# A change to a kernel

A Trainium2 kernel in raw Bass. Each change is traced through the code before it is run; then its result is given, and at the end why.

## The inputs

From the reference program:

~~~python
D_MODEL = 1024
BATCH = 1
SEQ = 512
DEPTH = 2
ATT_WIDTH = D_MODEL // 2
ATT_DIM = 64
ATT_HEADS = ATT_WIDTH // ATT_DIM
ATT_KV_HEADS = 2
KV_WIDTH = ATT_KV_HEADS * ATT_DIM
ROPE_DIM = ATT_DIM // 4
ROPE_THETA = 500000.0
CMP_BLOCK = 32
CMP_STRIDE = 16
SEL_BLOCK = 64
SEL_TOPK = 16
WINDOW = 512
Q_BLOCK = 128
FORCE_BONUS = 1.0e4
M_WIDTH = D_MODEL - ATT_WIDTH
M_HEADS = 4
M_DIM = M_WIDTH // M_HEADS
M_CHUNK = 64
M_CONV = 4
D_FF = ((8 * D_MODEL // 3 + 127) // 128) * 128
FFN_CONV = 3
RMS_EPS = 1e-6
IN_SIZES = (ATT_WIDTH, KV_WIDTH, KV_WIDTH, KV_WIDTH, KV_WIDTH, KV_WIDTH, KV_WIDTH,
            3 * ATT_HEADS, 2 * M_WIDTH, M_WIDTH, 2 * M_HEADS, M_WIDTH)
IN_COLS = sum(IN_SIZES)
kernel_name = 'hybrid_nsa_mlstm_convffn_adaln'
_drawn_inputs = setup_inputs
def setup_inputs(seed: int = 0) -> dict:
    key = jax.random.key(seed)
    ks = jax.random.split(key, 24)
    n = jax.random.normal
    L_ = DEPTH
    x = n(ks[0], (BATCH, SEQ, D_MODEL), jnp.float32)
    c = n(ks[1], (BATCH, D_MODEL), jnp.float32)
    offset = jax.random.randint(ks[2], (BATCH, 1), 0, 4096, dtype=jnp.int32)
    positions = offset + jnp.arange(SEQ, dtype=jnp.int32)[None, :]
    f_bias = jnp.linspace(3.0, 6.0, M_HEADS, dtype=jnp.float32)[None, :] + 0.1 * n(ks[3], (L_, M_HEADS))
    i_bias = 0.1 * n(ks[4], (L_, M_HEADS))
    return {
        'x': x,
        'c': c,
        'positions': positions,
        'norm1_g': 1.0 + 0.05 * n(ks[5], (L_, D_MODEL)),
        'norm2_g': 1.0 + 0.05 * n(ks[6], (L_, D_MODEL)),
        'ada_w': n(ks[7], (L_, D_MODEL, 6 * D_MODEL)) * (0.5 * D_MODEL ** -0.5),
        'ada_b': 0.02 * n(ks[8], (L_, 6 * D_MODEL)),
        'w_in': n(ks[9], (L_, D_MODEL, IN_COLS)) * D_MODEL ** -0.5,
        'cmp_pos': 0.1 * n(ks[10], (L_, 2, CMP_BLOCK, ATT_DIM)),
        'cmp_w1': n(ks[11], (L_, 2, CMP_BLOCK * ATT_DIM, ATT_DIM)) * (CMP_BLOCK * ATT_DIM) ** -0.5,
        'cmp_w2': n(ks[12], (L_, 2, ATT_DIM, ATT_DIM)) * ATT_DIM ** -0.5,
        'att_norm_g': 1.0 + 0.05 * n(ks[13], (L_, ATT_WIDTH)),
        'm_conv_w': n(ks[14], (L_, M_CONV, 2 * M_WIDTH)) * M_CONV ** -0.5,
        'm_conv_b': 0.02 * n(ks[15], (L_, 2 * M_WIDTH)),
        'm_gate_b': jnp.concatenate([i_bias, f_bias], axis=-1),
        'm_norm_g': 1.0 + 0.05 * n(ks[16], (L_, M_WIDTH)),
        'w_out': n(ks[17], (L_, D_MODEL, D_MODEL)) * D_MODEL ** -0.5,
        'ffn_up': n(ks[18], (L_, D_MODEL, 2 * D_FF)) * D_MODEL ** -0.5,
        'ffn_conv_w': n(ks[19], (L_, FFN_CONV, D_FF)) * FFN_CONV ** -0.5,
        'ffn_conv_b': 0.02 * n(ks[20], (L_, D_FF)),
        'ffn_down': n(ks[21], (L_, D_FF, D_MODEL)) * D_FF ** -0.5,
        'final_g': 1.0 + 0.05 * n(ks[22], (D_MODEL,)),
    }
def setup_inputs(seed=0):
    import zlib
    import numpy as np
    out = dict(_drawn_inputs(seed))
    spreads = {}
    factors = {'norm2_g': 2.8, 'att_norm_g': 3.295, 'm_conv_b': 8.0, 'm_norm_g': 3.756, 'ffn_conv_b': 8.0}
    for name, (base, spread) in spreads.items():
        noise = np.random.default_rng([zlib.crc32(name.encode()), seed]).standard_normal(out[name].shape)
        drawn = base * np.exp(spread * noise) if base else spread * noise
        out[name] = __import__('jax').numpy.asarray(drawn.astype(out[name].dtype))
    for name, factor in factors.items():
        out[name] = (out[name] * factor).astype(out[name].dtype)
    return out
~~~

## The kernel

This version passes the check below. Parts that the changes do not touch are left out, as marked.

~~~python
from contextlib import ExitStack
import numpy as np
import concourse.bass as bass
from concourse import mybir
dt = mybir.dt
F32, F32R, BF16 = dt.float32, dt.float32r, dt.bfloat16
ALU = mybir.AluOpType
ACT = mybir.ActivationFunctionType
AX = mybir.AxisListType
P = 128
D = 1024
T = 512
L = 2
KD = D // P
TT = T // P
F = 2816
KF = F // P
NH, DH, NG = 8, 64, 2
R = NH // NG
MH, MD = 4, 128
MC, FC = 4, 3
HALF = 8
CB, CS = 32, 16
# ... lines 24 to 31 left out
PARS = [("ada_b", 48), ("norm1_g", KD), ("norm2_g", KD), ("m_conv_w", 4 * KD), ("cmp_pos", CB),
        ("ffn_conv_b", KF), ("m_conv_b", KD), ("ffn_conv_w", 3 * KF), ("att_norm_g", KD // 2),
        ("m_norm_g", KD // 2)]
AB, N1, N2, MW, CP, FB, MB, FW, MG = (sum(n for _, n in PARS[:i]) for i in range(9))
NPAR = sum(n for _, n in PARS)
U_QKV, U_MV, U_MO, U_MQK, U_OUT, U_UP, U_DOWN, UNITS = 0, 6, 8, 10, 14, 18, 40, 52
SLOT = 2048
RAW, HI = 3, 2
AUNITS = 24
ARING = 4
EARLY = 8
# ... lines 43 to 48 left out
T_BANK = (4, 5, 7, 6)
NW = NH * TT
BH = 2
NB = NH // BH
# ... lines 53 to 59 stand in the diff
    before = [v for v in range(u) if slot_of(v) == slot_of(u)]
    return before[-1] + 1 if before else max(v for v in range(UNITS) if slot_of(v) == slot_of(u)) - UNITS + 1
def build(nc, x, c, positions, norm1_g, norm2_g, ada_w, ada_b, w_in, cmp_pos, cmp_w1, cmp_w2,
# ... lines 63 to 65 left out
    with ctx:
        cursor = [16512]
        def place(name, shape, dtype=F32, at=None):
            size = int(np.prod(shape[1:])) * (2 if dtype == BF16 else 4)
            if at is None:
# ... lines 71 to 87 left out
        asum = place("asum", [P, 2, T], at=hm_at)
# ... lines 89 to 100 left out
        par = place("par", [P, NPAR])
        cact = place("cact", [P, KD])
        mod = place("mod", [P, 48])
        am = place("am", [P, 2, KD])
# ... lines 105 to 109 left out
        a_raw = place("a_raw", [P, 2, SLOT])
# ... lines 111 to 134 left out
        a_slot = [a_raw[:, 0, :], a_raw[:, 1, :], a_mix[:, 0, :], a_mix[:, 1, :]]
# ... lines 136 to 144 left out
        gif = mix.place("gif", [P, TT, NGATE + 2 * MH])
        asum0 = place("asum0", [P, 2, T], at=mixt_at - 8256)
# ... lines 147 to 152 stand in the diff
        pos_i = place("pos_i", [P, TT], dt.int32, at=late + 4096)
        ang = place("ang", [P, TT, HALF], at=late + 4096 + 64)
# ... lines 155 to 182 left out
        psum = ctx.enter_context(nc.psum_tensor("psum", [P, 8, T], F32))
        bank = [psum[:, i, :] for i in range(8)]
        def sem(name):
            return ctx.enter_context(nc.semaphore(name))
# ... lines 187 to 192 stand in the diff
        s_const, s_ang, s_sin = sem("s_const"), sem("s_ang"), sem("s_sin")
        s_prT, s_pall, s_cact, s_xT = sem("s_prT"), sem("s_pall"), sem("s_cact"), sem("s_xT")
        s_hi, s_lo, s_used = sem("s_hi"), sem("s_lo"), sem("s_used")
        s_half = sem("s_half")
        s_aused, s_mod = sem("s_aused"), sem("s_mod")
        s_sqa, s_ss, s_ms, s_rt, s_dg, s_rb = (sem(n) for n in (
            "s_sqa", "s_ss", "s_ms", "s_rt", "s_dg", "s_rb"))
        s_sql = sem("s_sql")
        s_hm, s_hhi, s_hlo = sem("s_hm"), sem("s_hhi"), sem("s_hlo")
        s_proj = sem("s_proj")
        s_qev, s_pev, s_mvev, s_moev = (sem(n) for n in ("s_qev", "s_pev", "s_mvev", "s_moev"))
        s_vone = sem("s_vone")
        s_cv1, s_cv2, s_cv3 = sem("s_cv1"), sem("s_cv2"), sem("s_cv3")
        s_craw = sem("s_craw")
        s_rope = sem("s_rope")
        s_ift, s_ib, s_ln, s_rows, s_col, s_acol = (sem(n) for n in
                                                    ("s_ift", "s_ib", "s_ln", "s_rows", "s_col", "s_acol"))
        s_tp, s_thi, s_tev = sem("s_tp"), sem("s_thi"), sem("s_tev")
        s_hid, s_hids, s_cmp, s_cmpev = sem("s_hid"), sem("s_hids"), sem("s_cmp"), sem("s_cmpev")
        s_cS, s_csub, s_cexp, s_cT, s_cTev, s_cO, s_cev = (sem(n) for n in (
            "s_cS", "s_csub", "s_cexp", "s_cT", "s_cTev", "s_cO", "s_cev"))
        s_gat = sem("s_gat")
        s_S, s_nm, s_ST, s_exp, s_PV = (sem(n) for n in ("s_S", "s_nm", "s_ST", "s_exp", "s_PV"))
        s_nr, s_nrow = sem("s_nr"), sem("s_nrow")
        s_qm0, s_qm = sem("s_qm0"), sem("s_qm")
        s_oev, s_oT = sem("s_oev"), sem("s_oT")
        s_gated, s_comb, s_asq = sem("s_gated"), sem("s_comb"), sem("s_asq")
        s_mS, s_mW, s_mWS = sem("s_mS"), sem("s_mW"), sem("s_mWS")
        s_mO, s_mev = sem("s_mO"), sem("s_mev")
        s_rt2, s_mixa, s_mixm = sem("s_rt2"), sem("s_mixa"), sem("s_mixm")
        s_mT, s_mhi, s_mlo = sem("s_mT"), sem("s_mhi"), sem("s_mlo")
        s_xu = sem("s_xu")
        s_y1, s_y2, s_z, s_fv, s_fhi, s_flo = (sem(n) for n in (
            "s_y1", "s_y2", "s_z", "s_fv", "s_fhi", "s_flo"))
        s_fin, s_yT, s_yev = sem("s_fin"), sem("s_yT"), sem("s_yev")
        block = ctx.enter_context(nc.Block())
        def pair(i):
            return bank[2 * i], bank[2 * i + 1]
# ... lines 231 to 234 left out
        BESIDE, AHEAD = (0, 2, 3, 5, 7, 8, 8, 8, 8), (1, 0, 1, 1, 1, 0, 0, 0)
        def beside(z):
            b, i = z // BW + 1, z % BW
            return range(b * BW + BESIDE[i], b * BW + BESIDE[i + 1]) if b < NB else range(0)
# ... lines 239 to 272 left out
        def _(sp):
            for t in range(TT):
                sp.dma_start(xtok[:, t, :], x[0, t * P:(t + 1) * P, :]).then_inc(s_x, 16)
            sp.dma_start(gate_b[:], m_gate_b.rearrange("l (t h) -> h l t", t=2),
                         allow_slow_non_contiguous=True).then_inc(s_pos, 16)
            sp.wait_ge(s_par, 16 * len(loads))
            for i in range(EARLY):
                sp.dma_start(a_early[i].rearrange("p (k n) -> p k n", k=KD // 2),
                             ada_w.rearrange("l (k p) n -> l p k n", p=P)
                             [0, :, i % 2 * 4:i % 2 * 4 + 4, i // 2 * T:(i // 2 + 1) * T]).then_inc(s_e[i], 16)
            def load(l, u, parts):
                parts = list(parts)
                sp.wait_ge(s_used, l * UNITS + slot_need(u) + CREDIT)
                for dst, src in parts:
                    sp.dma_start(dst, src).then_inc(s_w[slot_of(u)], 16)
            def slot(u, k, n):
                return w_raw[:, slot_of(u), 0:k * n].rearrange("p (k n) -> p k n", k=k)
            def load_rows(l, u, w, col, n):
                half = (u % 2) * 4
                src = w.rearrange("l (k p) n -> l p k n", p=P)
                for i in range(2):
                    yield (slot(u, 4, n)[:, 2 * i:2 * i + 2, :],
                           src[l, :, half + 2 * i:half + 2 * i + 2, col:col + n])
            def load_cols(l, u, w, col, k0, k1):
                src = w.rearrange("l (k p) n -> l p k n", p=P)
                mid = (k1 - k0) // 2
                for a, b in ((0, mid), (mid, k1 - k0)):
                    yield slot(u, k1 - k0, 256)[:, a:b, :], src[l, :, k0 + a:k0 + b, col:col + 256]
# ... lines 301 to 314 stand in the diff
                elif u < 6:
                    half = (u % 2) * 4
                    src = w_in.rearrange("l (k p) n -> l p k n", p=P)
                    dst = slot(u, 4, 288)
                    load(l, u, [(dst[:, :, 0:280], src[l, :, half:half + 4, 1024:1304]),
                                (dst[:, :, 280:288], src[l, :, half:half + 4, C_IF:C_IF + 8])])
                elif u < U_MQK:
                    load(l, u, load_rows(l, u, w_in, C_MV if u < U_MO else C_MO, 512))
                else:
                    load(l, u, load_cols(l, u, w_in, C_MQK + (u - U_MQK) * 256, 0, KD))
            def load_up(l, u, j):
                src = ffn_up.rearrange("l (k p) n -> l p k n", p=P)
                dst = w_raw[:, slot_of(u), :].rearrange("p (k n) -> p k n", k=KD)
# ... lines 328 to 359 stand in the diff
                             otok[:, :, c8 * P:(c8 + 1) * P]).then_inc(s_out, 16)
            sp.wait_ge(s_out, 16 * KD)
        @block.gpsimd
        def _(pool):
# ... lines 364 to 416 left out
            for l in range(L):
# ... lines 418 to 433 left out
                for h in range(NH):
# ... lines 435 to 441 left out
                    if h >= 1:
                        pool.wait_ge(s_asq, l * NH + h)
                    g.tensor_tensor(sqb[:], o3, o3, ALU.mult).then_inc(s_comb, 1)
# ... lines 445 to 451 left out
                def hidden_low(l, f):
                    pool.wait_ge(s_fhi, l * KF + f + 1)
# ... lines 454 to 473 left out
        def _(act):
# ... lines 475 to 477 left out
            for i, row, src in sorted(loads, key=lambda x: -x[0]):
                act.dma_start(prow[row:row + src.shape[0], i, :], src).then_inc(s_par, 16)
# ... lines 480 to 491 left out
            def last_squares(first, norm, late=None):
                for i in range(2):
                    act.wait_ge(s_xu, first + KD - 1 + i)
                    if late is not None and i == 0:
                        act.wait_ge(s_ag, late)
                    if i == 0:
                        act.wait_ge(s_ss, norm)
                    s.activation(hm[:, i, :], xT[:, KD - 2 + i, :], ACT.Square).then_inc(s_sql, 1)
            def sqrt_table():
                s.activation(tiny[:], eps[:], ACT.Sqrt)
            def high(l, u, n=SLOT):
                r = slot_of(u)
                before = sum(slot_of(v) == r for v in range(u))
                per = sum(slot_of(v) == r for v in range(UNITS))
                act.wait_ge(s_w[r], l * (32 * per) + 32 * (before + 1))
# ... lines 507 to 518 left out
            def norm_high(chunks, shift, l, u):
                for c8 in range(KD):
# ... lines 521 to 523 left out
                    s.activation(h_hi[:, c8, :], hm[:, c8 % 3, :], ACT.Identity,
                                 bias=mod[:, shift + c8:shift + c8 + 1]).then_inc(s_hhi, 1)
# ... lines 526 to 535 left out
            for l in range(L):
                norm_root(2 * l)
                norm_high(2 * KD * l, 0, l, 1)
                def conv_first(c8):
                    s.activation(mqk[:, c8, :], bank[c8 % 4], ACT.Identity, bias=par[:, MB + c8:MB + c8 + 1],
                                 scale=par[:, MW + 3 * KD + c8:MW + 3 * KD + c8 + 1]).then_inc(s_cv1, 1)
# ... lines 542 to 553 left out
                for u in range(U_OUT):
# ... lines 555 to 566 left out
                    if u == U_MQK + 3:
                        act.wait_ge(s_col, l + 1)
                        cols = bank[6][:, 0:2 * TT * MH].rearrange("p (i t h) -> p i t h", i=2, t=TT)
                        s.activation(acol[:, 0], cols[:, 0], ACT.Copy)
                        s.activation(acol[:, 1], cols[:, 1], ACT.Exp, scale=-1.0).then_inc(s_acol, 1)
# ... lines 572 to 615 left out
                def evacuate(h):
                    act.wait_ge(s_PV, l * NW + TT * h + TT)
# ... lines 618 to 620 left out
                for z in range(NW):
# ... lines 622 to 631 left out
                    act.wait_ge(s_ST, l * NW + z + 1)
                    if z >= 2:
                        act.wait_ge(s_PV, l * NW + z - 1)
# ... lines 635 to 637 left out
                def mixer_high(c8):
                    act.wait_ge(s_mT, l * KD + c8 + 1)
                    s.activation(h_hi[:, c8, :], bank[c8 % 4], ACT.Copy,
                                 scale=par[:, MG + c8:MG + c8 + 1]).then_inc(s_mhi, 1)
                for h in range(MH + 1):
                    if h < MH:
                        for j in range(TT):
                            z = h * TT + j
                            n = (TT - j) * P
                            act.wait_ge(s_mS, l * 16 + z + 1)
                            if z >= 3:
                                act.wait_ge(s_mWS, l * 16 + z - 2)
                            s.activation(mw[:, z % 3, 0:n], pair(z % 3)[1][:, 0:n], ACT.Exp,
                                         bias=acol[:, 0, j, h:h + 1]).then_inc(s_mW, 1)
                    if h == 1:
                        act.wait_ge(s_asq, l * NH + NH)
# ... lines 654 to 667 left out
                for c8 in range(KD // 2, KD):
                    mixer_high(c8)
# ... lines 670 to 676 stand in the diff
                    unit_used(act, l, U_UP + f)
                    a_ps = pair(f % 3)[0]
                    s.activation(fy[:, f % 2, :], a_ps, ACT.Identity, bias=par[:, FB + f:FB + f + 1],
                                 scale=par[:, FW + 2 * KF + f:FW + 2 * KF + f + 1]).then_inc(s_y1, 1)
                    act.wait_ge(s_y2, l * KF + f + 1)
                    s.activation(fy[:, f % 2, :], fy[:, f % 2, :], ACT.Silu).then_inc(s_z, 1)
                    act.wait_ge(s_fv, l * KF + f + 1 + CREDIT)
                    s.activation(hid_hi[:, f, :], ft[:, f % 2, :], ACT.Copy).then_inc(s_fhi, 1)
                for f in range(KF):
                    high(l, U_UP + 2 + f, n=width(U_UP + 2 + f))
                    hidden_step(l, f)
                for u in range(U_DOWN + 2, UNITS):
                    high(l, u, n=width(u))
# ... lines 690 to 696 stand in the diff
                s.activation(otok[:, :, c8 * P:(c8 + 1) * P],
                             bank[c8 % 4].rearrange("p (t n) -> p t n", t=TT), ACT.Copy).then_inc(s_yev, 1)
        @block.vector
        def _(dve):
# ... lines 701 to 710 left out
            v.tensor_tensor(ang[:], posf[:].unsqueeze(2).broadcast_to([P, TT, HALF]),
                            invf[:].unsqueeze(1).broadcast_to([P, TT, HALF]), ALU.mult)
            dve.drain()
            MAGIC = 12582912.0
            v.tensor_scalar(angn[:], ang[:], float(1 / (2 * np.pi)), MAGIC, ALU.mult, ALU.add)
            dve.drain()
            v.tensor_scalar(angn[:], angn[:], MAGIC, None, ALU.subtract)
            for step in (C1, C2, C3):
                dve.drain()
                v.scalar_tensor_tensor(out=ang[:], in0=angn[:], scalar=-step, in1=ang[:], op0=ALU.mult, op1=ALU.add)
# ... lines 721 to 734 left out
            def rstd(n):
                dve.wait_ge(s_ss, n + 1)
                v.tensor_reduce(out=ms[:], in_=bank[7][:, 0:3 * TT].rearrange("p (s t) -> p t s", t=TT),
                                axis=AX.X, op=ALU.add).then_inc(s_ms, 1)
# ... lines 739 to 741 left out
                v.tensor_tensor(diag[:], ident[:].unsqueeze(1).broadcast_to([P, TT, P]),
                                ms[:].unsqueeze(2).broadcast_to([P, TT, P]), ALU.mult).then_inc(s_dg, 1)
                dve.wait_ge(s_rb, n + 1)
            def norm(l, n, chunks, which):
                rstd(n)
                shift = (0, 24)[which]
                for c8 in range(KD + 1):
                    if c8 < KD:
                        if c8 >= 3:
                            dve.wait_ge(s_hlo, chunks + c8 - 2)
                        v.scalar_tensor_tensor(out=hm[:, c8 % 3, :], in0=xT[:, c8, :],
                                               scalar=am[:, which, c8:c8 + 1], in1=bank[7],
                                               op0=ALU.mult, op1=ALU.mult).then_inc(s_hm, 1)
                    if c8 >= 1:
                        b = c8 - 1
                        dve.wait_ge(s_hhi, chunks + b + 1)
                        v.scalar_tensor_tensor(out=h_lo[:, b, :], in0=hm[:, b % 3, :],
# ... lines 759 to 771 stand in the diff
                        unit_used(dve, l, U_OUT + q if gate == 16 else U_DOWN + 3 * q + 2)
                    for e in range(2):
                        c8 = 2 * q + e
                        if c8 == KD - 1:
                            unit_used(dve, l, U_OUT + 3 if gate == 16 else UNITS - 1)
                        ps = (pair((q + 2) % 3) if gate == 16 else pair((q + 1) % 3))[e]
                        v.scalar_tensor_tensor(out=xT[:, c8, :], in0=ps, scalar=mod[:, gate + c8:gate + c8 + 1],
                                               in1=xT[:, c8, :], op0=ALU.mult, op1=ALU.add).then_inc(s_xu, 1)
            def multiply(j, src, sums):
                cols, dst = src.rearrange("p (k n) -> p k n", k=KD // 2), sums[:, j // 2 % 2, :]
                for kk in range(KD // 2):
                    k = j % 2 * (KD // 2) + kk
                    if k == 0:
                        last = v.tensor_scalar(dst, cols[:, kk, :], cact[:, k:k + 1], None, ALU.mult)
                    else:
                        last = v.scalar_tensor_tensor(out=dst, in0=cols[:, kk, :], scalar=cact[:, k:k + 1], in1=dst,
                                                      op0=ALU.mult, op1=ALU.add)
                    if kk == KD // 2 - 1:
                        last.then_inc(s_aused, 1)
                    if k < KD - 1:
# ... lines 792 to 808 stand in the diff
                for name, n in PARS:
                    at0 = l * step_of[name] + where[name]
# ... lines 811 to 821 stand in the diff
                if j % 2 == 0 and j >= 6:
                    dve.wait_ge(s_ag, j // 2 - 1)
                dve.wait_ge(s_e[j], 16)
                multiply(j, a_early[j], asum0)
# ... lines 826 to 843 stand in the diff
                        doubled(J_X, t, ps[:, 0:128])
                        doubled(J_X + 2, t, ps[:, 128:256])
# ... lines 846 to 860 left out
                v.tensor_tensor(rt[:, 0], x1, sinb, ALU.mult)
                v.tensor_tensor(rt[:, 1], x2, sinb, ALU.mult)
                dve.drain()
                v.tensor_tensor(x1, x1, cosb, ALU.mult)
                v.tensor_tensor(x2, x2, cosb, ALU.mult)
                dve.drain()
# ... lines 867 to 884 stand in the diff
                v.tensor_scalar(fb[:], bank[7][0:MH, :], gate_b[:, bass.ds(l, 1), 1:2].rearrange("h a b -> h (a b)"),
                                None, ALU.add)
                dve.drain()
                v.scalar_tensor_tensor(out=fe[:], in0=fb[:], scalar=-1.0, in1=fb[:], op0=ALU.mult, op1=ALU.max)
                dve.drain().then_inc(s_ib, 1)
                for n in range(4):
                    dve.wait_ge(s_tp, l * NJ + n + 1)
                    for half in range(2):
                        p0, p1 = half * DH, (half + 1) * DH
                        src = bank[T_BANK[n]][p0:p1, :].rearrange("p (n c s) -> p n c s", s=2, c=CS // 2)
                        for ab in range(2):
                            col = CP + n // 2 * CS + ab * (CS // 2)
                            last = v.tensor_tensor(
                                xab[p0:p1, n, ab, :].rearrange("p (n c) -> p n c", c=CS // 2), src[:, :, :, half],
                                par[p0:p1, col:col + CS // 2].unsqueeze(1).broadcast_to([DH, NCP, CS // 2]),
                                ALU.add)
# ... lines 901 to 908 left out
                for h in range(NH):
                    dve.wait_ge(s_thi, l * (NJ - 4) + 4 + h + 1)
                    low = qk[DH:P, h, :]
                    v.scalar_tensor_tensor(out=low, in0=bank[T_BANK[h % 4]][DH:P, :], scalar=DH ** -0.5,
                                           in1=low.bitcast(F32), op0=ALU.mult, op1=ALU.subtract).then_inc(s_tev, 1)
# ... lines 914 to 987 left out
                def maxima(w):
                    h, t = w // TT, w % TT
                    b, n = score_bank(w), (t + 1) * P
                    dve.wait_ge(s_S, l * NW + w + 1)
# ... lines 992 to 1007 left out
                def squares(h):
                    dve.wait_ge(s_comb, l * NH + h + 1)
                    v.tensor_reduce(out=ssq[:, :, h], in_=sqb[:], axis=AX.X, op=ALU.add).then_inc(s_asq, 1)
# ... lines 1011 to 1019 left out
                def mixer_low(c8):
                    dve.wait_ge(s_mhi, l * KD + c8 + 1)
                    v.scalar_tensor_tensor(out=h_lo[:, c8, :], in0=bank[c8 % 4],
                                           scalar=par[:, MG + c8:MG + c8 + 1], in1=h_hi[:, c8, :].bitcast(F32),
                                           op0=ALU.mult, op1=ALU.subtract).then_inc(s_mlo, 1)
# ... lines 1025 to 1042 left out
                for h in range(MH):
                    for j in range(TT):
# ... lines 1045 to 1048 left out
                        v.scalar_tensor_tensor(out=mws[:, h % 2, W_OFF[j]:W_OFF[j] + n],
                                               in0=pair(z % 3)[0][:, 0:n], scalar=MSCALE, in1=mw[:, z % 3, 0:n],
                                               op0=ALU.mult, op1=ALU.mult).then_inc(s_mWS, 1)
# ... lines 1052 to 1058 left out
                    if h == 1:
# ... lines 1060 to 1062 left out
                        for t in range(TT):
                            o3 = mixt[:, t, 0:T].rearrange("p (h d) -> p h d", h=NH)
                            last = v.tensor_tensor(o3, o3, ssq2[:, t, 0:NH].unsqueeze(2).broadcast_to([P, NH, DH]),
                                                   ALU.mult)
# ... lines 1067 to 1073 left out
                for h in range(MH):
                    o3 = mixt[:, :, T + h * MD:T + (h + 1) * MD]
                    v.tensor_tensor(o3, o3, ssq2[:, :, NH + h:NH + h + 1].broadcast_to([P, TT, MD]), ALU.mult)\
# ... lines 1077 to 1083 stand in the diff
                    y = fy[:, f % 2, :]
                    dve.wait_ge(s_y1, l * KF + f + 1)
                    v.scalar_tensor_tensor(out=y[:, 1:T], in0=a_ps[:, 0:T - 1],
                                           scalar=par[:, FW + KF + f:FW + KF + f + 1], in1=y[:, 1:T],
                                           op0=ALU.mult, op1=ALU.add)
                    dve.drain()
                    v.scalar_tensor_tensor(out=y[:, 2:T], in0=a_ps[:, 0:T - 2],
                                           scalar=par[:, FW + f:FW + f + 1], in1=y[:, 2:T],
                                           op0=ALU.mult, op1=ALU.add).then_inc(s_y2, 1)
                    dve.wait_ge(s_z, l * KF + f + 1)
                    dve.wait_ge(s_flo, l * KF + f - 1 + CREDIT)
# ... lines 1095 to 1103 stand in the diff
                    dve.wait_ge(s_yT, c8 - 2)
                v.scalar_tensor_tensor(out=hm[:, c8 % 3, :], in0=xT[:, c8, :],
                                       scalar=par_all[:, FROW // P, FROW % P + c8:FROW % P + c8 + 1], in1=bank[7],
                                       op0=ALU.mult, op1=ALU.mult).then_inc(s_fin, 1)
        @block.tensor
        def _(pe):
# ... lines 1110 to 1118 left out
            for c8 in range(KD):
                if c8 >= 6:
                    pe.wait_ge(s_xu, c8 - 5)
                for t in range(TT):
# ... lines 1123 to 1130 stand in the diff
                             start=True, stop=True)
                last.then_inc(s_ag, 1)
# ... lines 1133 to 1192 left out
            def column_unit(u, banks, nk, rhs, first, last, ready=None, between=None):
                for kk in range(nk):
                    if ready is not None:
                        ready(kk)
                    for e in range(2):
                        at = kk * 256 + e * P
                        hi, lo = rhs(kk)
                        ins = three(banks[e], w_hi[:, u % HI, at:at + P], w_lo[:, slot_of(u), at:at + P], hi, lo,
                                    first and kk == 0, last and kk == nk - 1)
                    if kk == nk - 1:
                        ins.then_inc(s_used, 1)
                    if between is not None:
                        between(kk)
# ... lines 1206 to 1218 left out
            def h_of(k):
                return h_hi[:, k, :], h_lo[:, k, :]
            pe.wait_ge(s_cact, 1)
            for i in range(4):
                for k in range(KD):
                    if i == 0 and k % 4 == 0:
                        pe.wait_ge(s_e[k // 4], 16)
                    at = k % 4 * T + i * P
                    last = m(bank[6][:, i:i + 1], a_early[k // 4][:, at:at + P], cact[:, k:k + 1],
                             start=(k == 0), stop=(k == KD - 1))
# ... lines 1229 to 1246 stand in the diff
                def transpose_chunk(n):
                    j = (J_X + n, J_K + n - 4, n - 8, n - 8)[n // 4]
                    if n == 0:
                        pe.wait_ge(s_rope, l + 1)
# ... lines 1251 to 1257 stand in the diff
                        last = nc.tensor.transpose(bank[T_BANK[n % 4]][:, t * P:(t + 1) * P], tok[:, j, t, :],
                                                   ident[:])
# ... lines 1260 to 1316 left out
                def scores(w, after_head=None):
# ... lines 1318 to 1322 left out
                    elif after_head is not None:
                        pe.wait_ge(s_gated, l * NH + after_head + 1)
                    elif w >= BW:
                        if w == BW:
                            pe.wait_ge(s_nrow, l * NB + 1)
                        pe.wait_ge(s_nm, l * NW + w)
                    elif w >= 2:
                        pe.wait_ge(s_nm, l * NW + w - 1)
# ... lines 1331 to 1336 left out
                def max_rows(b):
                    pe.wait_ge(s_nm, l * NW + (b + 1) * BW)
                    for h in range(BH):
                        for t in range(TT):
                            last = m(bank[6 + h][DH:DH + 2, t * P:(t + 1) * P], nmx[:, b, t, h, :], ident[:],
                                     start=True, stop=True)
# ... lines 1343 to 1349 stand in the diff
                def beside_mo2(kk):
                    for n in range(5 + 3 * kk, min(8 + 3 * kk, NJ)):
                        transpose_chunk(n)
                def beside_mqk(i, kk):
# ... lines 1354 to 1359 left out
                    elif i == 1:
# ... lines 1361 to 1365 left out
                    elif i == 2:
# ... lines 1367 to 1393 left out
                def key_scores(z):
# ... lines 1395 to 1405 left out
                    if z >= 2:
                        pe.wait_ge(s_exp, l * NW + z - 1)
# ... lines 1408 to 1414 left out
                    last.then_inc(s_ST, 1)
                def values(z):
                    h, kb = z // TT, z % TT
                    pe.wait_ge(s_exp, l * NW + z + 1)
                    if kb == 0:
                        if h == 0:
                            pe.wait_ge(s_nm, l * NW + BW)
# ... lines 1422 to 1428 left out
                def outputs(h):
                    pe.wait_ge(s_oev, l * NH + h + 1)
                    z = TT * (h + 1)
                    if z < NW and len(beside(z)):
                        pe.wait_ge(s_nm, l * NW + done_beside(z))
# ... lines 1434 to 1445 left out
                for z in range(NW):
                    ahead = AHEAD[z % BW]
# ... lines 1448 to 1459 left out
                def sources(z):
# ... lines 1461 to 1467 left out
                    m(bc[:, 0:P], identb[:], triT[:], start=False, stop=True).then_inc(s_mS, 1)
# ... lines 1469 to 1491 left out
                def mixed_chunk(c8):
                    if c8 >= 4:
                        pe.wait_ge(s_mixm, l * MH + c8 - 3)
# ... lines 1495 to 1502 left out
                for q in range(4):
                    u = U_OUT + q
# ... lines 1505 to 1507 left out
                    def mixed(kk):
                        if kk == KD // 2:
                            for c8 in range(KD // 2, KD):
                                mixed_chunk(c8)
                        pe.wait_ge(s_mlo, l * KD + kk + 1)
# ... lines 1513 to 1519 stand in the diff
                    pe.wait_ge(s_fv, l * KF + f - 2 + CREDIT)
                    for kk in range(KD):
                        if f == 0:
                            pe.wait_ge(s_hhi, l * 2 * KD + KD + kk + 1)
                            for e in range(2):
                                at = kk * 256 + e * P
                                ps = pair(f % 3)[e]
# ... lines 1527 to 1529 left out
                            for e in range(2):
                                at = kk * 256 + e * P
                                last = m(pair(f % 3)[e], w_hi[:, f % HI, at:at + P], h_lo[:, kk, :],
                                         start=False, stop=kk == KD - 1)
                        else:
                            for e in range(2):
                                at = kk * 256 + e * P
                                last = three(pair(f % 3)[e], w_hi[:, f % HI, at:at + P],
                                             w_lo[:, f % RAW, at:at + P], h_hi[:, kk, :], h_lo[:, kk, :],
                                             kk == 0, kk == KD - 1)
# ... lines 1540 to 1550 stand in the diff
                    if d % 3 == 0:
                        if q < 3:
                            pe.wait_ge(s_fv, l * KF + 20 + q + CREDIT)
                        else:
                            pe.wait_ge(s_xu, 2 * KD + 2 * KD * l + 2)
                    def made(kk):
                        pe.wait_ge(s_flo, l * KF + k0 + kk + 1 + CREDIT)
                    def hidden(kk):
                        return hid_hi[:, k0 + kk, :], hid_lo[:, k0 + kk, :]
                    if u == UNITS - 1:
                        last_unit(u, pair((q + 1) % 3), k1 - k0, hidden, False, 2 * l + 2)
                    else:
                        column_unit(u, pair((q + 1) % 3), k1 - k0, hidden, d % 3 == 0, d % 3 == 2,
                                    made if q == 0 else None)
            spread(2 * L)
# ... lines 1566 to 1589 left out
~~~

## The check

Each version is built for the chip and then run in the instruction-level simulator with its race detector on. The run must end, and the outputs must be finite and agree with the reference within bounds. A version can fail by a data race, a semaphore race, a deadlock, NaN or inf, wrong values, a read of memory that it has not written, or a refusal by the build. The simulator fills memory that was never written with NaN and refuses most reads of bytes that still belong to an earlier tile.

## Change 1, to the kernel above

~~~diff
--- before.py
+++ after.py
@@ -53,7 +53,10 @@
 BW = BH * TT
 W_OFF = [0, 512, 896, 1152]
 W_ALL = 1280
-NEXT_AT = {20: 0, 21: 1, 22: 2, 23: 3, 24: 4, 26: 5, 28: 6, 30: 7}
+AIN = 12
+AOUT = 20
+NEXT = 2 * AUNITS - AOUT
+NEXT_LOAD = {n: n + 2 for n in range(1, 22)} | {22: 24, 23: 25, 24: 26, 25: 28, 26: 29, 27: 31}
 def slot_of(u):
     return (u + (u >= U_DOWN)) % RAW
 def slot_need(u):
@@ -147,6 +150,8 @@
         a_mqk = place("a_mqk", [P, 2, SLOT], at=mqk_at)
         a_tok = place("a_tok", [P, 2, SLOT], at=tok_at + 16384)
         a_early = a_slot + [a[:, i, :] for a in (a_mqk, a_tok) for i in range(2)]
+        a_out = [a_tok[:, 0, :], a_tok[:, 1, :], a_raw[:, 0, :], a_mqk[:, 0, :], a_mqk[:, 1, :]]
+        a_half = [a_raw[:, 1, i * 2 * T:(i + 1) * 2 * T] for i in range(2)]
         xtok = place("xtok", [P, TT, D], at=tok_at)
         otok = place("otok", [P, TT, D], at=mixt_at)
         prow = place("prow", [P, 4, P], at=late)
@@ -187,6 +192,8 @@
         s_w = [sem(f"s_w{i}") for i in range(RAW)]
         s_a = [sem(f"s_a{i}") for i in range(ARING)]
         s_e = [sem(f"s_e{i}") for i in range(EARLY)]
+        s_n = [sem(f"s_n{i}") for i in range(2)]
+        s_nused = sem("s_nused")
         s_asum, s_ag = sem("s_asum"), sem("s_ag")
         s_cw = sem("s_cw")
         s_x, s_par, s_pos, s_out = sem("s_x"), sem("s_par"), sem("s_pos"), sem("s_out")
@@ -301,14 +308,31 @@
             def ada_rows(l, j):
                 return ada_w.rearrange("l (k p) n -> l p k n", p=P)[
                     l, :, j % 2 * 4:j % 2 * 4 + 4, j // 2 * T:(j // 2 + 1) * T]
-            def load_ada(l, j):
-                sp.wait_ge(s_aused, l * AUNITS + max(j - ARING + 1, EARLY))
-                sp.dma_start(a_slot[j % ARING].rearrange("p (k n) -> p k n", k=KD // 2), ada_rows(l, j))\
+            def load_ada(j):
+                sp.wait_ge(s_aused, EARLY)
+                sp.dma_start(a_slot[j % ARING].rearrange("p (k n) -> p k n", k=KD // 2), ada_rows(0, j))\
                     .then_inc(s_a[j % ARING], 16)
-            def load_next(l, after, i):
-                sp.wait_ge(s_aused, l * AUNITS + (AUNITS + i))
-                sp.dma_start(a_slot[1].rearrange("p (k n) -> p k n", k=KD // 2), ada_rows(after, i))\
+            def load_out(j):
+                i = j - AIN
+                if i < 2:
+                    sp.wait_ge(s_ST, NW)
+                elif i == 2:
+                    sp.wait_ge(s_asq, NH)
+                elif i < 5:
+                    sp.wait_ge(s_mS, MH * TT)
+                else:
+                    sp.wait_ge(s_aused, j - 5 + 1)
+                sp.dma_start(a_out[i % 5].rearrange("p (k n) -> p k n", k=KD // 2), ada_rows(0, j))\
                     .then_inc(s_e[i], 16)
+            def load_next(n):
+                l, j = divmod(AOUT + n, AUNITS)
+                for i in range(2):
+                    if n == 0:
+                        sp.wait_ge(s_mixm, MH)
+                    else:
+                        sp.wait_ge(s_nused, 2 * (n - 1) + i + 1)
+                    sp.dma_start(a_half[i].rearrange("p (k n) -> p k n", k=2), ada_rows(l, j)[:, 2 * i:2 * i + 2, :])\
+                        .then_inc(s_n[i], 16)
             def load_w_in(l, u):
                 if u < 4:
                     load(l, u, load_rows(l, u, w_in, (u // 2) * 512, 512))
@@ -328,32 +352,39 @@
                 load(l, u, [(dst[:, :, 0:P], src[l, :, :, j * P:(j + 1) * P]),
                             (dst[:, :, P:2 * P], src[l, :, :, F + j * P:F + (j + 1) * P])])
             for l in range(L):
-                after = L - 1 - l
                 for u in range(RAW):
                     load_w_in(l, u)
-                for j in range(EARLY, EARLY + 2):
-                    load_ada(l, j)
+                for j in range(EARLY, AIN) if l == 0 else ():
+                    load_ada(j)
                 for i in range(2):
                     sp.dma_start(w1[:, i, :, :], cmp_w1.rearrange("l i (c p) j -> l p i c j", p=P)[l, :, i])\
                         .then_inc(s_cw, 16)
                 for u in range(RAW, U_OUT):
                     load_w_in(l, u)
-                    for j in {3: range(10, 14), 4: range(14, 18), 5: (18, 19), 6: (20, 21), 8: (22, 23)}.get(u, ()):
-                        load_ada(l, j)
                     if u == 11:
-                        sp.wait_ge(s_aused, l * AUNITS + AUNITS)
+                        sp.wait_ge(s_aused, AIN if l == 0 else 2 * AUNITS)
                         sp.dma_start(w2[:], cmp_w2.rearrange("l i j d -> l j i d")[l]).then_inc(s_cw, 16)
                 for u in range(U_OUT, U_UP):
+                    if l == 0 and u == U_OUT + 3:
+                        for j in range(AIN, AIN + 6):
+                            load_out(j)
                     load(l, u, load_cols(l, u, w_out, (u - U_OUT) * 256, 0, KD))
+                    if l == 0 and u == U_OUT + 3:
+                        for j in range(AIN + 6, AOUT):
+                            load_out(j)
+                def beside(step):
+                    if l == 0 and step == 0:
+                        load_next(0)
+                    for n in range(1, NEXT):
+                        if l == 0 and NEXT_LOAD[n] == step:
+                            load_next(n)
                 for j in range(KF):
                     load_up(l, U_UP + j, j)
-                    if j in NEXT_AT:
-                        load_next(l, after, NEXT_AT[j])
+                    beside(j)
                 for d in range(UNITS - U_DOWN):
                     u = U_DOWN + d
                     load(l, u, load_cols(l, u, ffn_down, (d // 3) * 256, *DOWN_K[d % 3]))
-                    if KF + d in NEXT_AT:
-                        load_next(l, after, NEXT_AT[KF + d])
+                    beside(KF + d)
             for c8 in range(KD):
                 sp.wait_ge(s_yev, c8 + 1)
                 sp.dma_start(out[0].rearrange("(t p) n -> p t n", p=P)[:, :, c8 * P:(c8 + 1) * P],
@@ -670,7 +701,7 @@
                 for u in (16, 17, 18):
                     high(l, u)
                 sqrt_table()
-                last_squares(KD + 2 * KD * l, 2 * l + 1)
+                last_squares(KD + 2 * KD * l, 2 * l + 1, AOUT // 2 if l == 0 else None)
                 norm_root(2 * l + 1)
                 norm_high(2 * KD * l + KD, 24, l, 19)
                 def hidden_step(l, f):
@@ -690,7 +721,7 @@
                 if l + 1 < L:
                     high(l + 1, 0)
                 sqrt_table()
-                last_squares(2 * KD + 2 * KD * l, 2 * l + 2, l * (AUNITS // 2) + (AUNITS + EARLY) // 2)
+                last_squares(2 * KD + 2 * KD * l, 2 * l + 2, AUNITS if l == 0 else None)
             norm_root(2 * L)
             for c8 in range(KD):
                 act.wait_ge(s_yT, c8 + 1)
@@ -759,13 +790,10 @@
                                                scalar=mod[:, shift + b:shift + b + 1],
                                                in1=h_hi[:, b, :].bitcast(F32),
                                                op0=ALU.add, op1=ALU.subtract).then_inc(s_hlo, 1)
-            def x_update(l, gate, ada=None, ahead=None):
+            def x_update(l, gate, before=None):
                 for q in range(4):
-                    if q == 3 and ahead is not None:
-                        ahead()
-                    for i in (4, 5) if q == 0 else (5 + q,) if q < 3 else ():
-                        if ada is not None:
-                            ada(l, AUNITS + i)
+                    if before is not None:
+                        before(q)
                     if q == 3:
                         dve.wait_ge(s_half, 2 * l + (1 if gate == 16 else 2))
                     else:
@@ -792,17 +820,37 @@
                         dve.drain()
                     else:
                         dve.drain().then_inc(s_asum, 1)
-            def ada(l, j):
-                if j % 2 == 0:
+            def ada(unit):
+                g, half = divmod(unit, 2)
+                if half == 0:
                     dve.drain()
-                    dve.wait_ge(s_ag, l * (AUNITS // 2) + j // 2 - 1)
-                if j < AUNITS:
-                    dve.wait_ge(s_a[j % ARING],
-                                l * (16 * (AUNITS - EARLY) // ARING) + 16 * ((j - EARLY) // ARING + 1))
-                    multiply(j, a_slot[j % ARING], asum)
+                    dve.wait_ge(s_ag, g - 1)
+                if unit < AIN:
+                    dve.wait_ge(s_a[unit % ARING], 16)
+                    src = a_slot[unit % ARING]
+                elif unit < AOUT:
+                    dve.wait_ge(s_e[unit - AIN], 32)
+                    src = a_out[(unit - AIN) % 5]
                 else:
-                    dve.wait_ge(s_e[j - AUNITS], 16 * l + 32)
-                    multiply(j, a_slot[1], asum)
+                    src = a_raw[:, 1, :]
+                cols, acc = src.rearrange("p (k n) -> p k n", k=KD // 2), asum[:, g % 2, :]
+                for kk in range(KD // 2):
+                    if unit >= AOUT and kk % 2 == 0:
+                        dve.wait_ge(s_n[kk // 2], 16 * (unit - AOUT + 1))
+                    k = half * (KD // 2) + kk
+                    if k == 0:
+                        last = v.tensor_scalar(acc, cols[:, kk, :], cact[:, k:k + 1], None, ALU.mult)
+                    else:
+                        last = v.scalar_tensor_tensor(out=acc if k < KD - 1 else asum[:, g % 2, :], in0=cols[:, kk, :],
+                                                      scalar=cact[:, k:k + 1], in1=acc, op0=ALU.mult, op1=ALU.add)
+                    if unit >= AOUT and kk % 2:
+                        last.then_inc(s_nused, 1)
+                    if kk == KD // 2 - 1:
+                        dve.drain().then_inc(s_aused, 1)
+                    if k < KD - 1:
+                        dve.drain()
+                    else:
+                        dve.drain().then_inc(s_asum, 1)
             def parameters(l):
                 flat = par_all[:].rearrange("p a b -> p (a b)")
                 at = 0
@@ -811,11 +859,16 @@
                     v.tensor_copy(par[:, at:at + n], flat[:, at0:at0 + n])
                     at += n
                 dve.drain()
-                dve.wait_ge(s_ag, l * (AUNITS // 2) + EARLY // 2)
-                v.tensor_tensor(mod[:, 0:16], bank[6][:, 0:16], par[:, AB:AB + 16], ALU.add)
-                dve.drain()
-                v.scalar_tensor_tensor(out=am[:, 0, :], in0=mod[:, 8:16], scalar=1.0, in1=par[:, N1:N1 + KD],
-                                       op0=ALU.add, op1=ALU.mult)
+            def modulation(n, c0, c1):
+                dve.wait_ge(s_ag, n)
+                v.tensor_tensor(mod[:, c0:c1], bank[6][:, c0:c1], par[:, AB + c0:AB + c1], ALU.add)
+                dve.drain()
+                if c0 < 16 <= c1:
+                    v.scalar_tensor_tensor(out=am[:, 0, :], in0=mod[:, 8:16], scalar=1.0, in1=par[:, N1:N1 + KD],
+                                           op0=ALU.add, op1=ALU.mult)
+                if c0 < 40 <= c1:
+                    v.scalar_tensor_tensor(out=am[:, 1, :], in0=mod[:, 32:40], scalar=1.0, in1=par[:, N2:N2 + KD],
+                                           op0=ALU.add, op1=ALU.mult)
                 dve.drain().then_inc(s_mod, 1)
             dve.wait_ge(s_cact, 1)
             for j in range(2, EARLY):
@@ -826,18 +879,18 @@
             for l in range(L):
                 if l == 0:
                     parameters(0)
+                    modulation(EARLY // 2, 0, 16)
                 norm(l, 2 * l, 2 * KD * l, 0)
+                if l == 1:
+                    modulation(AUNITS, 40, 48)
                 def doubled(j, t, src):
                     return v.tensor_copy(tok[:, j:j + NG, t, :].rearrange("p g (s d) -> p g s d", s=2),
                                          src.rearrange("p (g s d) -> p g s d", g=NG, s=1)
                                          .broadcast_to([P, NG, 2, DH]))
-                for j in range(EARLY, 16):
-                    ada(l, j)
+                for unit in range(EARLY, AIN) if l == 0 else ():
+                    ada(unit)
                 for i in range(TT, 3 * TT):
                     group, t = i // TT, i % TT
-                    if i == 2 * TT:
-                        for j in range(16, 18):
-                            ada(l, j)
                     projected(dve, l, group, t)
                     ps = bank[i % PB]
                     if group == 1:
@@ -867,18 +920,12 @@
                 v.tensor_tensor(x1, x1, rt[:, 1], ALU.subtract)
                 v.tensor_tensor(x2, x2, rt[:, 0], ALU.add)
                 dve.drain().then_inc(s_rope, 1)
-                for j in range(18, AUNITS):
-                    ada(l, j)
-                dve.wait_ge(s_ag, l * (AUNITS // 2) + AUNITS // 2)
-                v.tensor_tensor(mod[:, 16:48], bank[6][:, 16:48], par[:, AB + 16:AB + 48], ALU.add)
+                if l == 0:
+                    modulation(AIN // 2, 16, 24)
                 v.memset(hidk[:], 0.0)
                 v.memset(arow[:].bitcast(F32), 0.0)
                 v.memset(hidv[:], 0.0)
                 v.memset(vcmp[:], 0.0)
-                dve.drain()
-                v.scalar_tensor_tensor(out=am[:, 1, :], in0=mod[:, 32:40], scalar=1.0, in1=par[:, N2:N2 + KD],
-                                       op0=ALU.add, op1=ALU.mult)
-                dve.drain().then_inc(s_mod, 1)
                 dve.wait_ge(s_ift, l + 1)
                 v.tensor_scalar(ib[:], bank[5][0:MH, :], gate_b[:, bass.ds(l, 1), 0:1].rearrange("h a b -> h (a b)"),
                                 None, ALU.add)
@@ -1077,7 +1124,12 @@
                         .then_inc(s_mixm, 1)
                 for c8 in range(KD // 2, KD):
                     mixer_low(c8)
-                x_update(l, 16)
+                def before_out(q):
+                    for unit in (range(12, 15), range(15, 18), range(18, AOUT), ())[q]:
+                        ada(unit)
+                    if q == 3:
+                        modulation(AOUT // 2, 24, 40)
+                x_update(l, 16, before_out if l == 0 else None)
                 norm(l, 2 * l + 1, 2 * KD * l + KD, 1)
                 def hidden_step(l, f):
                     a_ps, v_ps = pair(f % 3)
@@ -1095,9 +1147,18 @@
                     v.tensor_tensor(ft[:, f % 2, :], v_ps, y, ALU.mult).then_inc(s_fv, 1)
                 for f in range(KF):
                     hidden_step(l, f)
-                    if f >= KF - 4:
-                        ada(l, AUNITS + f - KF + 4)
-                x_update(l, 40, ada, (lambda: parameters(l + 1)) if l + 1 < L else None)
+                    if l == 0:
+                        ada(AOUT + f)
+                        if f == 6:
+                            modulation(AUNITS // 2, 40, 48)
+                def before_down(q):
+                    if q == 0:
+                        parameters(1)
+                    if q == 2:
+                        modulation(AUNITS // 2 + 10, 0, 40)
+                    for n in ((22, 23), (24, 25), (26, 27), ())[q]:
+                        ada(AOUT + n)
+                x_update(l, 40, before_down if l == 0 else None)
             rstd(2 * L)
             for c8 in range(KD):
                 if c8 >= 3:
@@ -1123,8 +1184,10 @@
                     last = nc.tensor.transpose(bank[c8 % 6][:, t * P:(t + 1) * P],
                                                xtok[:, t, c8 * P:(c8 + 1) * P], ident[:])
                 last.then_inc(s_xT, 1)
-            def ada_sums(l, g, src=asum):
-                pe.wait_ge(s_asum, l * (AUNITS // 2) + g + 1)
+            def ada_sums(g, src=asum):
+                pe.wait_ge(s_asum, g + 1)
+                if g in (AUNITS // 2, AUNITS - 2):
+                    pe.wait_ge(s_mod, 4 if g == AUNITS // 2 else 5)
                 for i in range(4):
                     at = 4 * (g % (AUNITS // 2)) + i
                     last = m(bank[6][:, at:at + 1], src[:, g % 2, i * P:(i + 1) * P], ones[:, 0:1],
@@ -1229,18 +1292,18 @@
             last.then_inc(s_ag, 1)
             pe.drain().then_inc(s_aused, 2)
             pe.drain().then_inc(s_asum, 1)
-            ada_sums(0, 1, asum0)
+            ada_sums(1, asum0)
             sum_squares(0)
             for g in range(2, EARLY // 2):
-                ada_sums(0, g, asum0)
+                ada_sums(g, asum0)
             for l in range(L):
                 spread(2 * l)
-                ada_at_step = {(1, 3): 4, (2, 1): 5, (2, 3): 6, (3, 1): 7, (5, 3): 8, (7, 1): 9, (7, 3): 10,
-                               (8, 0): 11}
+                ada_at_step = {(1, 3): 4, (2, 1): 5, (U_OUT + 1, 1): 6, (U_OUT + 1, 6): 7, (U_OUT + 2, 3): 8,
+                               (U_OUT + 2, 7): 9} if l == 0 else {}
                 def beside_ada(u):
                     def between(kk):
                         if (u, kk) in ada_at_step:
-                            ada_sums(l, ada_at_step[u, kk])
+                            ada_sums(ada_at_step[u, kk])
                     return between
                 for u in range(U_MV):
                     token_unit(l, u, 512 if u < 4 else 288, beside_ada(u))
@@ -1251,7 +1314,7 @@
                     elif n in (1, 2):
                         pe.wait_ge(s_ib, l + 1)
                     elif n == 3:
-                        pe.wait_ge(s_mod, l * 2 + 2)
+                        pe.wait_ge(s_mod, 2 if l == 0 else 6)
                     else:
                         pe.wait_ge(s_tev, l * NJ + n - 3)
                     for t in range(TT):
@@ -1343,7 +1406,6 @@
                     last.then_inc(s_nr, 1)
                 def beside_mo1(kk):
                     if kk == 0:
-                        ada_sums(l, ada_at_step[U_MO, 0])
                         gate_rows()
                     for n in ((0,), (), (1, 2), (3, 4))[kk]:
                         transpose_chunk(n)
@@ -1513,7 +1575,7 @@
                     if q == 3:
                         last_unit(u, pair((q + 2) % 3), KD, h_of, True, 2 * l + 1)
                     else:
-                        column_unit(u, pair((q + 2) % 3), KD, h_of, True, True, mixed if q == 0 else None)
+                        column_unit(u, pair((q + 2) % 3), KD, h_of, True, True, mixed if q == 0 else None, beside_ada(u))
                 spread(2 * l + 1)
                 def up(l, f):
                     pe.wait_ge(s_lo, l * UNITS + U_UP + f + 1)
@@ -1540,11 +1602,11 @@
                     last.then_inc(s_used, 1)
                 for f in range(KF):
                     up(l, f)
-                    if f == KF - 1:
-                        ada_sums(l, AUNITS // 2)
+                    if l == 0 and f % 2 and f >= 3:
+                        ada_sums(AOUT // 2 + (f - 3) // 2)
                 for d in range(UNITS - U_DOWN):
-                    if d in (2, 5, 8):
-                        ada_sums(l, AUNITS // 2 + {2: 1, 5: 2, 8: 3}[d])
+                    if l == 0 and d in (1, 4, 7, 10):
+                        ada_sums(AUNITS - 4 + (d - 1) // 3)
                     u, q = U_DOWN + d, d // 3
                     k0, k1 = DOWN_K[d % 3]
                     pe.wait_ge(s_lo, l * UNITS + u + 1)
~~~

### Trace

1. Hunks in order.
- Constants: AIN=12, AOUT=20, NEXT=28 and a NEXT_LOAD table replace NEXT_AT.
- Views: `a_out` (a_tok 0/1, a_raw 0, a_mqk 0/1) and `a_half` (two 1024-element halves of a_raw 1).
- Semaphores: s_n[0..1] and s_nused.
- SP: load_ada covers only units 8..11; load_out covers 12..19; load_next covers 20..47; the w2 wait becomes 12 or 48.
- ACT: last_squares waits s_ag 10 and 24, in layer 0 only.
- DVE: x_update takes `before(q)`; `ada` takes a global unit; `modulation(n,c0,c1)` is split out; memsets lose one drain; ada moves into w_out, FFN and down.
- PE: ada_sums takes a global g, with s_mod waits at g=12 and 22; its positions move; transpose chunk 3 waits s_mod 2 or 6; column_unit gets a `between`.

2. Unit numbering. `divmod(AOUT + n, AUNITS)` gives (0,20) for n=0, (0,23) for n=3, (1,0) for n=4 and (1,23) for n=27. Group g=unit//2 writes bank 6 columns 4*(g%12). Thus g=10,11 fill 40..47, g=12..21 fill 0..39, and g=22,23 fill 40..47. The modulation calls need s_ag 4, 6, 10, 12, 22 and 24 for columns 0:16, 16:24, 24:40, 40:48, 0:40 and 40:48. Each count covers its columns. For (0,40) both `c0 < 16 <= c1` and `c0 < 40 <= c1` hold, so both am rows are made; (24,40) makes row 1; (16,24) and (40,48) make none. This is correct.

3. s_mod order: 1 at (0,16), 2 at (16,24), 3 at (24,40), 4 at f=6, 5 in before_down(2), 6 after layer 1's norm. The waits 2 and 6 at chunk 3 and 4 and 5 in ada_sums match.

4. Can PE write bank 6 while DVE reads it? The Trainium skill's PSUM page makes same-bank access an error even at different columns.
- modulation(10): the next writer is g=10, which waits s_asum 11, from units 20,21 later on DVE.
- modulation(12) at f=6: g=12's sums were ready at f=5, so asum alone would not guard; `pe.wait_ge(s_mod, 4 ...)` does.
- modulation(22): g=22's sum is ready in before(1), and s_mod 5 guards it.
- modulation(24): PE first takes bank 6 at transpose chunk 3, which waits 6.
- modulation(6): the same with 2.
Other w_out and FFN groups use pair(0..2), banks 0..5. No collision is found.

5. load_out. Units 12..19 are i=0..7, views 0,1,2,3,4,0,1,2. Unit 17 waits s_aused 13, so unit 12 is finished; 18 waits 14; 19 waits 15. s_aused is 8 after the early units and one per unit afterwards. s_e[i] carried 16 from the early load, so `wait_ge(s_e[unit - AIN], 32)` means the new load's full 16. First use of the views: s_ST>=32, s_asq>=8 and s_mS>=16 mark the last key scores, squares and mLSTM source products. The placements they overlap are largely left out, so only the match with those readers can be stated.

6. Does w_out deadlock? SP blocks at load_out(17) until unit 12. Unit 12 needs s_e[0] and s_ag 5, plus mixer_low; none needs weight 17, since ACT finishes mixer_high before `for u in (16, 17, 18)`. Load 18 of ada waits unit 13 and 19 waits unit 14; unit 14 (g=7) needs s_ag 6, already met. PE (15,1) does g=6 from before(0). Unit 16 needs s_ag 7, met there. PE (15,6) does g=7 once unit 15 runs, after x_update q=0, needing only unit 14 used. Unit 18 needs s_ag 8. PE (16,7) does g=9 after units 18,19, which follow q=1 and unit 15 used. modulation(10) then passes. No cycle.

7. load_next halves. Half 0 holds kk 0,1 and half 1 holds kk 2,3; each is 2*512 elements. DVE waits `s_n[kk // 2]` for 16*(n+1). Reload of half i waits s_nused 2(n-1)+i+1: for n=1 that is 1 and 2, incremented at kk=1 and kk=3 of unit 20. For n=27 it is 53 and 54. The increments sit on the last reading instruction, after a drain of the previous one. Could two in-flight loads share s_n[i]? Load n+1 is issued only after DVE has passed the full wait of load n, so no.

8. FFN order. load_next(n) at step n+2 waits for unit 20+n-1, on DVE after hidden_step(n-1). ACT's hidden_step(n-1) follows `high(U_UP + 2 + n-1)`, loaded at step n+1, already issued. Conversely, for f=1 to 19, ada(20+f) needs step f+2, whose weight slot needs PE's up(f-1); for f=20 and 21 that slot needs up(f). PE after up(3) does g=10 (units at f=0,1); up(7) does g=12 (f=4,5, s_mod at f=6, which needs up(6)); up(21) does g=19 (f=18,19). Unit 26 waits s_ag 12, given after up(5). All precede.

9. Down. Unit 41 needs step 23; that load of weight 41 needs up(21) used. PE d=1 does g=20 from unit 41. Units 42,43 use steps 24,25; weight 43 needs d=0 used. PE d=4 does g=21. Units 44,45 use steps 26,28; weight 46 needs d=3. modulation(22) needs g=21 at d=4, and x_update q=1 needs d=5; PE at d=7 then gets s_mod 5. Units 46,47 use steps 29,31; weight 49 needs d=6. PE d=10 does g=23. No cycle.

10. asum shares hm's address. Unit 20 overwrites it after norm, whose DVE loop waited every s_hhi. In w_out, units 12.. write it after all mixer_low, so PE's earlier reads of it are past; PE completes in order. ACT's square writes wait s_ag 10 and 24, the last g=9 and g=23. In layer 1 no ada remains, so None leaves no reader. Within the two alternating rows, group g waits s_ag g-1, meaning group g-2 was read.

11. parameters(1) moved to q=0. Are par's layer-0 readers finished? ACT's last conv read is before s_y1 of f=21, which DVE waited for; modulation at f=6 is DVE's own and ends in a drain. Layer 1's `modulation(AUNITS, 40, 48)` rewrites the columns 40:48 made there only after that layer-0 x_update.

12. Removed waits. Layer 1's w1 load lost its load_ada wait on s_aused 32. Before it, `load(1, 1)` waits s_used 52 plus CREDIT, and d=10 on PE waited for s_asum 24, which follows unit 47; that is at least as strong. The memset drain is gone, but the drains ending in s_ib follow, and PE waits s_ib at chunk 1 before chunk 3.

13. Legality: the new operands are existing SBUF dtypes and one-bank PSUM reads by DVE; `between` fits column_unit's last argument. Three extra semaphores are few against the 256 on the core, of which some are reserved. Views add no space.

14. The riskiest new access is modulation's read of bank 6 amid running ada_sums, closed by `pe.wait_ge(s_mod, 4 if g == AUNITS // 2 else 5)`. Remaining doubt is the left-out placements behind `a_out` and `a_half`. The forecast is a pass.

Verdict before the run: it passes the check (chance of passing: 82 in 100).

### Result

The version passed the check. It also gave the right result on a Trainium2 chip.

## Why change 1 passed

A near version failed with a data race:

~~~text
PsumBankConflict: PSUM bank conflict (core 0): DVE READ(psum) and the earlier PE WRITE(psum) both use PSUM bank 6, partitions 0-31, and nothing orders them: the earlier instruction is PE instruction #2156 and engine DVE is only synchronized with PE instructions through #2104.
Prior Instruction I-7245 :  PE Matmult out=[dt.float32@psum_set+3075:[[4096, 128], [1, 1]]] in=[dt.float32@ones_67_set:[[128, 128], [1, 1]], dt.float32@asum_61_set+384:[[1024, 128], [1, 128]]] start_tensor_calc=True stop_tensor_calc=True tile_size=(128, 128) tile_position=(0, 0)  update:S[s_ag]++1
[cut]
~~~

From that version to this one:

~~~diff
--- before.py
+++ after.py
@@ -1187,4 +1187,6 @@
             def ada_sums(g, src=asum):
                 pe.wait_ge(s_asum, g + 1)
+                if g in (AUNITS // 2, AUNITS - 2):
+                    pe.wait_ge(s_mod, 4 if g == AUNITS // 2 else 5)
                 for i in range(4):
                     at = 4 * (g % (AUNITS // 2)) + i
~~~

The easiest place to break is PSUM bank 6, where PE keeps writing group sums while DVE reads finished columns. At f=6 DVE runs `modulation(AUNITS // 2, 40, 48)`. Its wait for s_ag 12 covers only g=0..11. The sums of g=12 come from units 24 and 25, multiplied at f=4 and f=5, so s_asum 13 can be met before that read. PE issues g=12 after up(7). Only `pe.wait_ge(s_mod, 4 if g == AUNITS // 2 else 5)` holds it until the read is drained and s_mod reaches 4.

The near version lacks this wait. Its message names a PE write at psum+3075, which is bank 6, column 3, from asum+384. That is i=3, row 0, so g=12. The DVE instruction is not printed beyond READ(psum). It is likely the bank-6 read of the f=6 modulation. Different columns do not help: the message and the Trainium skill's PSUM page both judge by bank and 32-partition quadrant.

The same line holds g=22 for s_mod 5. Its sum is ready from before_down(1), while `modulation(AUNITS // 2 + 10, 0, 40)` reads in before_down(2). That half alone was not run. The other reads are covered: g=4 and g=10 need later DVE units, and chunk 3 waits for s_mod 2 or 6.

The trace in hindsight. Step 4 decided it: it found that s_asum alone would not guard g=12, and named the wait whose removal the near run shows to be fatal. Recounted: s_mod runs 1 to 6, g=12 uses f=4 and f=5, and units 41, 43, 45 and 47 load at steps 23, 25, 28 and 31. Step 4 leaves out `modulation(EARLY // 2, 0, 16)`, and step 7 leaves out load_next(0), which waits s_mixm 4. Steps 5 and 10 rested partly on left-out placements. The simulator pass settles those for the build and its race detector. The separate chip run gave the right result.

To carry over. When accumulation groups are moved so that PE writes a PSUM bank while DVE reads other columns of it, check for each read that the next PE write waits on a signal given after that read, not only on its own input being ready.
